# A change to a kernel

A Trainium2 kernel in raw Bass. Each change is traced through the code before it is run; then its result is given, and at the end why.

## The inputs

From the reference program:

~~~python
D_MODEL = 1024
BATCH = 1
SEQ = 512
DEPTH = 2
N_HEADS_A = 8
HEAD_DIM_A = 64
WIDTH_A = N_HEADS_A * HEAD_DIM_A
DILATED_PATTERNS = ((128, 1), (512, 4), (2048, 16))
N_POOL_GROUPS = 4
POOL_WINDOWS = (2, 4, 8, 16)
WIDTH_B = D_MODEL // 2
POOL_GROUP_DIM = WIDTH_B // N_POOL_GROUPS
MIX_WIDTH_EVEN = WIDTH_A + WIDTH_B
IN_WIDTH_EVEN = 3 * WIDTH_A + WIDTH_B
REL_BUCKETS = 32
REL_MAX_DISTANCE = 2048
N_HEADS_C = 4
INNER_C = 2 * D_MODEL
HEAD_DIM_C = INNER_C // N_HEADS_C
CONV_WIDTH = 4
QKV_BLOCK = 4
MLSTM_CHUNK = 64
D_FF = 256 * ((8 * D_MODEL // 3 + 255) // 256)
FFN_RESIDUAL = 0.5
RMS_EPS = 1e-6
N_EVEN = (DEPTH + 1) // 2
N_ODD = DEPTH // 2
kernel_name = 'hybrid_dilated_pool_mlstm_macaron'
~~~

The reference program's inputs, by name, type and shape:

~~~text
x: float32 [1, 512, 1024]
rel_bias: float32 [32, 8]
norm_gains: float32 [2, 3, 1024]
ffn_w_gate: float32 [2, 2, 1024, 2816]
ffn_w_up: float32 [2, 2, 1024, 2816]
ffn_w_down: float32 [2, 2, 2816, 1024]
ev_w_in: float32 [1, 1024, 2048]
ev_q_gain: float32 [1, 64]
ev_k_gain: float32 [1, 64]
ev_pool_w: float32 [1, 4, 128, 128]
ev_pool_scale: float32 [1, 512]
ev_w_out: float32 [1, 1024, 1024]
od_w_in: float32 [1, 1024, 4096]
od_conv_w: float32 [1, 4, 2048]
od_conv_b: float32 [1, 2048]
od_wq: float32 [1, 512, 4, 4]
od_wk: float32 [1, 512, 4, 4]
od_wv: float32 [1, 512, 4, 4]
od_w_gates: float32 [1, 6144, 8]
od_b_gates: float32 [1, 8]
od_skip: float32 [1, 2048]
od_out_gain: float32 [1, 2048]
od_w_out: float32 [1, 2048, 1024]
~~~

## The kernel

This version passes the check below. Parts that the changes do not touch are left out, as marked.

~~~python
import math
from contextlib import ExitStack
import numpy as np
import concourse.bass as bass
from concourse import mybir
F32 = mybir.dt.float32
F32R = mybir.dt.float32r
ACT = mybir.ActivationFunctionType
ALU = mybir.AluOpType
LOG_EXP = "natural_log_exp_and_others"
P = 128
T = 512
DM = 1024
KX = DM // P
# ... lines 15 to 17 left out
SLOTS = 4
KMAX = 8
EPS = 1e-6
HA, EA = 8, 64
NG = 4
WINDOWS = (2, 4, 8, 16)
PAD = 16
# ... lines 25 to 28 left out
HC = 4
INNER = 2 * DM
CT = INNER // P
HT_ = CT // HC
EC = INNER // HC
TAPS = 4
TT = T // P
Q_FFN = (0, 19, 32, 57)
Q_EIN, Q_EOUT = 13, 17
Q_OIN, Q_OOUT = 45, 53
# ... lines 39 to 43 left out
PAIRED = (0, 4, 1, 5, 2, 6, 3, 7)
GAIN_OF = (0, 2, 3, 5)
# ... lines 46 to 51 stand in the diff
K_ID, K_ONE, K_HS, K_MASK, K_FIX, K_SEL, K_ROW = 0, 128, 256, 384, 416, 480, 516
NCST = 521
# ... lines 54 to 100 left out
def core_items():
# ... lines 102 to 104 left out
    return {item: r for r, item in enumerate(items)}
def trunk(nc, xT, par_d, cst_d, hot_d, relb_d, w3_d, wgr_d, poolw_d, pick_d, gu_d, down_d, down2_d, ein_d, eout_d,
          oin_d, oout_d, skew_d, out_d):
    ctx = ExitStack()
    with ctx:
        def sb(name, shape, dt=F32):
# ... lines 111 to 116 stand in the diff
        PAR = sb("PAR", [P, NPAR])
        CST = sb("CST", [P, NCST])
        W3 = sb("W3", [P, 5, CT, 4])
        WP = sb("WP", [P, 2 * CT, 2 * HC])
        EPST = sb("EPST", [P, 1])
# ... lines 122 to 124 left out
        ACOL = sb("ACOL", [P, TT, HC])
# ... lines 126 to 129 left out
        TB = T * 4
        ring0 = region("ring", 2 * SLOTS * KMAX * P * 4)
        xr0 = region("x_region", 16 * TB)
        hr0 = region("h_region", 16 * TB)
        e0 = region("mixer_region", 35 * TB)
        tmp0 = region("tmp_region", 8 * TB)
        def at(name, shape, base, offset, dt=F32):
            return nc.alloc_sbuf_tensor_at(name, shape, dt, offset=base + offset)
        SB = KMAX * P * 4
        RING = at("RING", [P, 2 * SLOTS * KMAX * P], ring0, 0)
        RAW = [RING[:, 2 * s * KMAX * P:(2 * s + 1) * KMAX * P] for s in range(SLOTS)]
        LO = [at(f"LO{s}", [P, KMAX * P], ring0, 2 * s * SB, F32R) for s in range(SLOTS)]
        HI = [at(f"HI{s}", [P, KMAX * P], ring0, (2 * s + 1) * SB, F32R) for s in range(SLOTS)]
        TMP = at("TMP", [P, 8, T], tmp0, 0)
        XHL = at("XHL", [P, 2, KX, T], xr0, 0, F32R)
        XH, XL = XHL[:, 0], XHL[:, 1]
        HH = at("HH", [P, 8, T], hr0, 0, F32R)
# ... lines 147 to 153 left out
        SQB = at("SQB", [P, 8, T], e0, 8 * TB)
# ... lines 155 to 157 left out
        WSUM = at("WSUM", [P, 2, PAD + T], e0, 24 * TB + NG * (PAD + T) * 4)
        POOLW = at("POOLW", [P, NG, P], e0, 31 * TB)
        ROWH = at("ROWH", [P, T], tmp0, 5 * TB, F32R)
        ROWL = at("ROWL", [P, T], tmp0, 6 * TB, F32R)
        PICK = at("PICK", [P, 8 * P], e0, 32 * TB)
        PICKR = at("PICKR", [P, 8 * P], e0, 32 * TB, F32R)
# ... lines 164 to 178 stand in the diff
        VH = at("VH", [P, CT, T], e0, 0, F32R)
        VL = at("VL", [P, HT_, T], ring0, 6 * SB, F32R)
        VLAST = at("VLAST", [P, HT_, T], ring0, 6 * SB)[:, :, T - P:]
        BD = at("BD", [P, HT_, P], xr0, 12 * TB)
        SQX = at("SQX", [P, T], xr0, 15 * TB)
        SUMH = at("SUMH", [P, T], xr0, 13 * TB, F32R)
        SUML = at("SUML", [P, T], xr0, 14 * TB, F32R)
        SQY = at("SQY", [P, T], xr0, 21 * TB // 2)
# ... lines 187 to 197 left out
        DLO = at("DLO", [P, KMAX * P], tmp0, 4 * TB, F32R)
# ... lines 199 to 202 left out
        GT, SG, SR, HT = (TMP[:, 2 * i:2 * i + 2, :] for i in range(4))
        ident = CST[:, K_ID:K_ID + P]
        ones = CST[:, K_ONE:K_ONE + P]
        def par(col):
            return PAR[:, col:col + 1]
# ... lines 208 to 216 stand in the diff
        hi_ready, lo_ready, unit_done = sem("hi_ready"), sem("lo_ready"), sem("unit_done")
        bank_free = sem("bank_free")
# ... lines 219 to 222 left out
        small_ready = sem("small_ready")
        bias_ready, bias_sum, bias_staged = sem("bias_ready"), sem("bias_sum"), sem("bias_staged")
# ... lines 225 to 232 stand in the diff
            sem(n) for n in ("s_done", "s_shift", "p_exp", "p_inv", "p_ready", "pt_done", "pt_ready", "pv_done"))
        attn_hi, attn_lo, diff_ready, pool_mm, pool_hi, pool_lo = (
            sem(n) for n in ("attn_hi", "attn_lo", "diff_ready", "pool_mm", "pool_hi", "pool_lo"))
        tap0, conv_step, xc_ready, sz_ready, prep_ready = (
            sem(n) for n in ("tap0", "conv_step", "xc_ready", "sz_ready", "prep_ready"))
        gate_sum, gate_rows, fg_rows, fg_abs, log_rows = (
            sem(n) for n in ("gate_sum", "gate_rows", "fg_rows", "fg_abs", "log_rows"))
        a_rows, m_rows, rows_out, max_in, floor_in, sel_ready, a_turned, acol_ready = (
            sem(n) for n in ("a_rows", "m_rows", "rows_out", "max_in", "floor_in", "sel_ready", "a_turned",
# ... lines 242 to 247 stand in the diff
        num_done, den_abs, num_sq, ssq_step, tstd_ready, num_read = (
            sem(n) for n in ("num_done", "den_abs", "num_sq", "ssq_step", "tstd_ready", "num_read"))
# ... lines 250 to 264 left out
        ITEM = core_items()
# ... lines 266 to 279 left out
        SPREAD_BANK = (4, 5, 6, 7, 5, 4, 6, 7)
        def mix_bank(m):
            return 5 - m % 2
# ... lines 283 to 288 stand in the diff
            for r in range(ITEM[item] - 2, ITEM[item] + 1):
                eng.wait_ge(item_read[r % 3], r // 3 + 1)
# ... lines 291 to 323 left out
        block = ctx.enter_context(nc.Block())
        @block.sync
        def _(sp):
# ... lines 327 to 342 left out
            def block_ffn(f, q0, after):
# ... lines 344 to 386 left out
                if f == 2:
                    sp.dma_start(WGR[:].rearrange("p a c o n -> p (a c o n)"), wgr_d).then_inc(prep_in, 16)
                    keys = w3_d[:, 1].rearrange("(g m) c i -> g m (c i)", m=4)
                    for n in range(4):
                        sp.dma_start(WKR[:, n].rearrange("p c i -> p (c i)"),
                                     keys[:, n, :].unsqueeze(1).to_broadcast([P // 4, 4, 4 * CT])
                                     ).then_inc(prep_in, 16)
                for j in range(SLOTS if after is not None else 0):
                    load(q0 + NU // 4 + 2, j, after[j])
# ... lines 396 to 420 stand in the diff
            x_tile(0)
# ... lines 422 to 471 left out
        def _(pe):
            def unit(q, j, kt, hi, lo, order=None, ready=None, bank=None):
                bank = j if bank is None else bank
# ... lines 475 to 477 left out
            def products(j, bank, order, n0, n1, hi, lo, ready=None):
                for n in range(n0, n1):
# ... lines 480 to 485 left out
                    last = pe.matmul(PS[bank][:], LO[j][:, c], hi(k), start=False, stop=(n == len(order) - 1))
# ... lines 487 to 494 left out
            def start_of_stage(q, r):
                for n0, n1 in ((0, KX - 1), (KX - 1, KX)):
                    for j in range(2):
                        pe.wait_ge(lo_ready, 4 * q + j + 1)
                        pe.wait_ge(bank_free, 4 * q + j + 1)
                        products(j, j, x_order(r), n0, n1, xh, xl, x_tile_ready(r) if j == 0 else None)
                if r == 2:
# ... lines 502 to 508 stand in the diff
                    for j in range(2):
# ... lines 510 to 516 stand in the diff
                unit_with_norm(0, 0, 3)
            def unit_with_norm(q, r, j=2):
                pe.wait_ge(lo_ready, 4 * q + j + 1)
                pe.wait_ge(bank_free, 4 * q + j + 1)
# ... lines 521 to 536 left out
            def block_ffn(f, q0, r):
                base = 4 * q0
                def product(out, w_hi, w_lo, tokens, fresh=True, shares=False):
                    for k in range(4):
# ... lines 541 to 545 left out
                        last = pe.matmul(out, w_lo[:, c], both[:, 0, :], start=False, stop=(k == 3),
# ... lines 547 to 814 left out
            def odd_mixer():
# ... lines 816 to 818 left out
                def bank(item):
                    r = ITEM[item]
                    if r >= 3:
                        pe.wait_ge(item_read[r % 3], r // 3)
                    return PS[5 + r % 3]
                for u in range(4, 2 * CT):
                    unit(q0 + u // 4, u % 4, KX, xh, xl)
                    m, z = u - GATE_UNIT, u - CT
                    if 0 <= m < CT and m % 4 == 3:
# ... lines 828 to 830 left out
                        for n in (m - 2, m):
                            for g, (tokens, tile) in enumerate(((XC, n - 1), (XC, n), (XM, n - 1), (XM, n))):
                                last = pe.matmul(AUX[32 * g:32 * g + 2 * HC, :], WP[:, g // 2 * CT + tile, :],
# ... lines 834 to 839 left out
                    if z == 12:
                        pe.wait_ge(a_rows, 1)
                        for j in range(TT):
                            last = pe.transpose(PS[6][:, HC * j:HC * j + HC], TMP[0:HC, 4, j * P:j * P + P],
                                                ident[0:HC, 0:HC])
                        last.then_inc(a_turned, 1)
                def mean_square(h):
                    pe.wait_ge(den_abs, h + 1)
                    pe.wait_ge(ssq_step, 3 * h + 3)
# ... lines 849 to 857 stand in the diff
                        last = pe.matmul(ps[:, j * P:j * P + P], XM[:, HT_ * h + c, j * P:j * P + P],
                                         (BD if h % 2 else BD0)[:, c, :], start=True, stop=True)
                    last.then_inc(item_done, 1)
# ... lines 861 to 870 stand in the diff
                    for name, c in head_order(h):
# ... lines 872 to 879 left out
                    if h == 0:
                        pe.wait_ge(bank_free, 4 * Q_OOUT + 4)
                    one = SELR[:, HC:HC + 1].to_broadcast([P, P])
                    for j in range(PARTS):
                        pe.wait_ge(ptl_ready, PARTS * h + j + 1)
                        pth, ptl = PTH[:, PO[j]:PO[j + 1]], PTL[:, PO[j]:PO[j + 1]]
                        keys = slice(j * P, j * P + P)
# ... lines 887 to 924 left out
        def _(act):
            steps = [0]
            def link(ins):
                steps[0] += 1
                ins.then_inc(scalar_step, 1)
                act.wait_ge(scalar_step, steps[0])
            def split_hi(q, j, kt):
                act.wait_ge(weights_in[j], 16 * (q + 1))
                act.activation(HI[j][:, 0:kt * P], RAW[j][:, 0:kt * P], ACT.Copy).then_inc(hi_ready, 1)
# ... lines 934 to 1136 left out
            def even_mixer():
# ... lines 1138 to 1149 left out
                for n in range(12):
                    if n < 8:
                        act.wait_ge(bank_free, N_EIN + n + 5)
                        act.activation(SQB[:, n, :], QK[:, n, :], ACT.Square).then_inc(qk_sq, 1)
# ... lines 1154 to 1158 left out
                    if n == 7:
                        act.wait_ge(prep_in, 48)
# ... lines 1161 to 1169 stand in the diff
                        window_mean(0)
                def exponentials(st):
# ... lines 1172 to 1211 left out
                for m in range(8):
                    if m % 2:
                        act.wait_ge(bank_free, N_ATTN + m // 2 + 5)
# ... lines 1215 to 1221 left out
            def odd_mixer():
                def silu_conv(c):
                    act.wait_ge(conv_step, 3 * c + 3)
# ... lines 1225 to 1231 stand in the diff
                                       bias=PAR[rows, C_BG:C_BG + 1]).then_inc(gate_rows, 1)
                def log_sigmoid():
                    act.preload_act_table_set(LOG_EXP)
                    act.wait_ge(fg_rows, 1)
                    act.activation(TMP[0:HC, 3, :], PS[5][32:32 + HC, :], ACT.Abs).then_inc(fg_abs, 1)
# ... lines 1237 to 1248 stand in the diff
                        act.wait_ge(bank_free, 4 * (Q_OIN + lq) + j + 5)
                        if c < CT:
                            if c == 13:
                                act.wait_ge(prep_ready, 2)
                            act.activation(XC[:, c, :], XM[:, c, :], ACT.Identity, scale=par(C_CONV + 3 * CT + c),
# ... lines 1254 to 1261 stand in the diff
                            gates()
                        if c == CT + 9:
                            log_sigmoid()
                        if c == CT + 10:
# ... lines 1266 to 1268 left out
                            act.dma_start(skew_d[0:HC, 0:2, 0:T], TMP[0:HC, 2:4, :]).then_inc(rows_out, 16)
# ... lines 1270 to 1278 left out
                def square_numerator(h, c):
                    if h >= 0:
                        act.wait_ge(num_done, 5 * h + c + 1)
                        if c == 3:
                            act.wait_ge(ssq_step, 3 * h + 1)
                        act.activation((SQ[:], SQX[:], SQY[:], SQX[:])[c], PS[c][:], ACT.Square).then_inc(num_sq, 1)
# ... lines 1285 to 1288 left out
                def value_high(h, c):
# ... lines 1290 to 1295 stand in the diff
                def weight(h, j):
                    if h and j:
                        act.wait_ge(key_sum, (TT - 1) * (h - 1) + j)
                        if j == TT - 1:
# ... lines 1300 to 1302 left out
                    act.activation(WT[j], TMP[:, 6, j * P:], ACT.Exp, scale=-1.0,
                                   bias=ACOL[:, j, h:h + 1]).then_inc(wt_exp, 1)
                def product_high(h, j):
                    read_out(act, (h, "s", j))
                    act.activation(PTH[:, PO[j]:PO[j + 1]], WT[j], ACT.Copy).then_inc(pth_ready, 1)
# ... lines 1308 to 1319 stand in the diff
                    value_high(h, 2)
# ... lines 1321 to 1333 left out
                    y_high(h - 2, 3)
# ... lines 1335 to 1342 stand in the diff
                root(HC - 1)
                y_high(HC - 2, 2)
                y_high(HC - 2, 3)
                split_hi(Q_OOUT, 3, 8)
                for lq in range(4):
                    for j in range(SLOTS):
# ... lines 1349 to 1352 left out
                        if lq == 0:
# ... lines 1354 to 1356 left out
            act.activation(ATT[:, 0, 0:1], EPST[:], ACT.Copy)
            act.wait_ge(par_in, 16)
# ... lines 1359 to 1367 stand in the diff
                start_half(j, 0)
            start_tile(2)
# ... lines 1370 to 1391 left out
        def _(dve):
            steps = [0]
            def link(ins):
                steps[0] += 1
                ins.then_inc(vector_step, 1)
                dve.wait_ge(vector_step, steps[0])
            def split_lo(q, j, kt):
                dve.wait_ge(hi_ready, 4 * q + j + 1)
                dve.tensor_tensor(LO[j][:, 0:kt * P], RAW[j][:, 0:kt * P], HI[j][:, 0:kt * P].bitcast(F32),
                                  ALU.subtract).then_inc(lo_ready, 1)
# ... lines 1402 to 1760 left out
            def odd_mixer():
                def conv(c):
                    dve.wait_ge(tap0, c + 1)
                    for n, back in enumerate((1, 2, 3)):
                        if n:
                            dve.wait_ge(conv_step, 3 * c + n)
# ... lines 1767 to 1772 stand in the diff
                    link(dve.tensor_scalar(la, PS[5][32:32 + HC, :], 0.0, None, ALU.min))
                    dve.wait_ge(log_rows, 1)
                    link(dve.tensor_tensor(la, la, fg, ALU.subtract))
                    link(dve.tensor_tensor_scan(fg, ones[0:HC, 0:1].to_broadcast([HC, T]), la, 0.0, ALU.mult,
                                                ALU.add))
                    dve.tensor_tensor(la, PS[5][0:HC, :], fg, ALU.subtract).then_inc(a_rows, 1)
                    dve.wait_ge(a_rows, 1)
                    link(dve.tensor_tensor_scan(TMP[0:HC, 2, :], la, la, 0.0, ALU.max, ALU.max))
                    dve.tensor_tensor(fg, fg, TMP[0:HC, 2, :], ALU.add).then_inc(m_rows, 1)
                for lq in range(8):
                    for j in range(SLOTS):
                        c = 4 * lq + j
                        if c >= CT + 2:
                            dve.wait_ge(sz_ready, c - CT - 1)
                        scaled(Q_OIN + lq, j, XM[:, c, :] if c < CT else GT[:, c % 2, :])
                        if c == CT + 10:
# ... lines 1789 to 1796 stand in the diff
                                            PS[6][:, 0:TT * HC]).then_inc(acol_ready, 1)
                def item(h, name, c):
# ... lines 1799 to 1810 stand in the diff
                    link(dve.tensor_tensor(RSTD[:], RSTD[:], TMP[:, 7, :], ALU.max))
                    dve.scalar_tensor_tensor(RSTD[:], RSTD[:], EPS, RSTD[:], ALU.mult, ALU.mult).then_inc(den_ready, 1)
                def head_factor(h):
                    dve.wait_ge(den_ready, h + 1)
                    dve.wait_ge(column_sum, h + 1)
                    dve.scalar_tensor_tensor(RSTD[:], PS[4][:], 1.0 / EC, RSTD[:], ALU.mult,
                                             ALU.add).then_inc(factor_ready, 1)
                def scale_numerator(h, c):
                    if c == 0:
                        dve.wait_ge(tstd_ready, h + 1)
                    if h:
                        dve.wait_ge(y_pre, HT_ * (h - 1) + c + 1)
                    dve.scalar_tensor_tensor(TMP[:, 2 + c, :], PS[c][:], par(C_GAIN + HT_ * h + c), RSTD[:],
                                             ALU.mult, ALU.mult).then_inc(num_read, 1)
                def add_skip(h, c):
                    ch = HT_ * h + c
                    dve.wait_ge(num_read, ch + 1)
                    dve.scalar_tensor_tensor(XC[:, ch, :], XC[:, ch, :], par(C_SKIP + ch), TMP[:, 2 + c, :],
# ... lines 1829 to 1838 stand in the diff
                    dve.tensor_tensor(WT[j], ps[:, 0:T - P * j], WT[j], ALU.mult).then_inc(read, 1)
                def weighted_low(h, j):
                    dve.wait_ge(pth_ready, PARTS * h + j + 1)
                    dve.tensor_tensor(PTL[:, PO[j]:PO[j + 1]], WT[j], PTH[:, PO[j]:PO[j + 1]].bitcast(F32),
                                      ALU.subtract).then_inc(ptl_ready, 1)
                def add_keys(h, j):
                    if j > 1:
                        dve.wait_ge(key_sum, (TT - 1) * h + j - 1)
                    else:
                        dve.wait_ge(ptl_ready, PARTS * h + 1)
                    dve.wait_ge(item_read[ITEM[(h, "s", j)] % 3], ITEM[(h, "s", j)] // 3 + 1)
                    dve.tensor_tensor(WT[0][:, j * P:], WT[0][:, j * P:], WT[j], ALU.add).then_inc(key_sum, 1)
# ... lines 1851 to 1857 stand in the diff
                for j in range(1, TT):
                    weighted_low(0, j - 1)
                    weighted(0, j)
                for j in range(1, TT):
# ... lines 1862 to 1869 stand in the diff
                    value_low(h, 2)
# ... lines 1871 to 1882 left out
                    for j in range(1, TT):
                        add_keys(h, j)
                    add_skip(h - 1, 0)
# ... lines 1886 to 1901 stand in the diff
                split_lo(Q_OOUT, 3, 8)
                split_lo(Q_OOUT + 1, 0, 8)
# ... lines 1904 to 1910 left out
                for lq in range(1, 4):
                    for j in range(SLOTS):
                        out_tile(lq, j)
            dve.memset(EPST[:], EPS).then_inc(small_ready, 1)
            dve.wait_ge(par_in, 16)
# ... lines 1916 to 1924 stand in the diff
            new_x_tile(0, 2)
# ... lines 1926 to 1945 left out
        def _(pool):
            steps = [0]
            def link(ins):
                steps[0] += 1
                ins.then_inc(pool_step, 1)
                pool.wait_ge(pool_step, steps[0])
# ... lines 1952 to 2001 left out
            def gate_weights():
                pool.wait_ge(prep_in, 64)
                flat = [CT, 4, 2 * HC]
                for t in range(3):
                    last = pool.tensor_tensor(WGR[:, t], WGR[:, t], W3[:, t].unsqueeze(3).to_broadcast([P] + flat),
# ... lines 2007 to 2009 left out
                for n, t in enumerate((0, 2)):
# ... lines 2011 to 2013 left out
                    pool.tensor_tensor(out, out, WGR[:, t, :, 3, :], ALU.add).then_inc(prep_ready, 1)
            def joined_weights():
                pool.wait_ge(prep_in, 128)
                queries = W3[:, 0].unsqueeze(1).to_broadcast([P, 4, CT, 4])
                link(pool.tensor_tensor(QKP[:], WKR[:], queries, ALU.mult))
                for i in (0, 2):
# ... lines 2020 to 2035 stand in the diff
                    pool.wait_ge(den_ready, min(h + 1, HC - 1) + 1)
                pool.wait_ge(y_pre, n + 1)
                pool.wait_ge(sz_ready, n + 1)
                pool.tensor_tensor(XC[:, n, :], XC[:, n, :], SZ[:, n, :], ALU.mult).then_inc(y_ready, 1)
            def y_low(h, c):
                n = HT_ * h + c
                pool.wait_ge(yh_ready, n + 1)
                pool.tensor_tensor(YL[:, n, :], XC[:, n, :], YH[:, n, :].bitcast(F32),
                                   ALU.subtract).then_inc(yl_ready, 1)
            def causal(h, j):
# ... lines 2046 to 2052 stand in the diff
            for g in range(NG):
                pool_group(g)
            for n in range(N_POOL, N_POOL + 8):
                if n == N_POOL:
                    pool.wait_ge(lo_ready, N_POOL)
# ... lines 2058 to 2062 left out
            gate_weights()
            joined_weights()
# ... lines 2065 to 2070 stand in the diff
                for c in range(HT_ if h >= 2 else 0):
                    gated(h - 2, c)
                for j in range(TT):
# ... lines 2074 to 2079 stand in the diff
                for c in range(HT_):
                    y_low(h, c)
# ... lines 2082 to 2087 left out
def lay_out(a):
# ... lines 2089 to 2100 left out
    bias = np.zeros((P, 1), np.float32)
# ... lines 2102 to 2131 left out
~~~

## The check

Each version is built for the chip and then run in the instruction-level simulator with its race detector on. The run must end, and the outputs must be finite and agree with the reference within bounds. A version can fail by a data race, a semaphore race, a deadlock, NaN or inf, wrong values, a read of memory that it has not written, or a refusal by the build. The simulator fills memory that was never written with NaN and refuses most reads of bytes that still belong to an earlier tile. The race detector takes semaphore waits and drains, with what follows from them, as order. Queue order serves between TensorE's matmuls and transposes, except in the row-tile case below; on another engine it does not order a compute instruction's write after an earlier compute instruction's read, whatever the distance. It also counts as data races, when nothing orders them, two engines on one PSUM bank and 32-partition quadrant, reads included; two matmuls from different row tiles of one tiling mode into one bank and quadrant; and two Pool instructions in which different Q7 cores both read or both write the same 16 partitions, the cores being counted from each operand's start partition. A wait on an engine's compute instruction covers its earlier compute instructions. Most reads of SBUF or PSUM bytes last written under another tensor's name are refused, padding included.

## Change 1, to the kernel above

~~~diff
--- before.py
+++ after.py
@@ -46,6 +46,7 @@
 TH_ = T // 2
 GATE_UNIT = 8
 WARM = 12
+FIRST = 8
 SPREAD = (4, 0, 5, 1, 6, 2, 7, 3)
 C_NORM, C_CONV, C_CONVB, C_SKIP, C_GAIN, C_PSC, C_QG, C_KG, C_BG = 0, 48, 112, 128, 144, 160, 164, 165, 166
 NPAR = 167
@@ -111,6 +112,7 @@
             return ctx.enter_context(nc.sbuf_tensor(name, shape, dt))
         def sem(name):
             return ctx.enter_context(nc.semaphore(name))
+        x0 = -(-nc.sbuf_base // 32) * 32
         X = sb("X", [P, KX, T])
         RSTD = sb("RSTD", [P, T])
         SQ = sb("SQ", [P, T])
@@ -164,15 +166,19 @@
         WGR = at("WGR", [P, 3, CT, 4, 2 * HC], e0, 29 * TB)
         XM = at("XM", [P, CT, T], e0, 0)
         XC = at("XC", [P, CT, T], e0, CT * TB)
-        AM0 = at("AM0", [P, HT_, P], e0, 2 * CT * TB)
+        AMH0 = at("AMH0", [P, HT_, P], e0, 2 * CT * TB, F32R)
+        AML = at("AML", [P, HT_, P], e0, (2 * CT + 2) * TB, F32R)
         BD0 = at("BD0", [P, HT_, P], e0, (2 * CT + 1) * TB)
         WKR = at("WKR", [P, 4, CT, 4], e0, (2 * CT + 2) * TB)
         QKP = at("QKP", [P, 4, CT, 4], e0, (2 * CT + 2) * TB + TB // 2)
         YH = at("YH", [P, CT, T], e0, 0, F32R)
         YL = at("YL", [P, CT, T], e0, CT * TB, F32R)
         SZ = at("SZ", [P, CT, T], hr0, 0)
-        Q = at("Q", [P, HT_, T], xr0, 0)
-        AM = at("AM", [P, HT_, P], xr0, 4 * TB)
+        QH = at("QH", [P, HT_, T], xr0, 0, F32R)
+        QL = at("QL", [P, HT_, T], ring0, 4 * SB, F32R)
+        QT = at("QT", [P, HT_, P], xr0, 13 * TB)
+        KEYS = [at("KEYS0", [P, HT_, 2, T], x0, 0, F32R), at("KEYS1", [P, HT_, 2, T], ring0, 0, F32R)]
+        AMH1 = at("AMH1", [P, HT_, P], xr0, 4 * TB, F32R)
         PO = [0] + [sum(T - P * i for i in range(j)) for j in range(1, TT + 1)]
         PTL = at("PTL", [P, PO[TT]], xr0, 5 * TB, F32R)
         PTH = at("PTH", [P, PO[TT]], xr0, 8 * TB, F32R)
@@ -208,9 +214,9 @@
         BANKS = ctx.enter_context(nc.psum_tensor("BANKS", [P, 8, T], F32))
         PS = [BANKS[:, b, :] for b in range(8)]
         AUX = PS[4]
-        x_in = [sem(f"x_in{m}") for m in range(KX)]
+        moved = [sem(f"moved{m}") for m in range(KX)]
         half_in = [sem(f"half_in{j}") for j in range(2)]
-        warm_ready, start_hi, start_lo = sem("warm_ready"), sem("start_hi"), sem("start_lo")
+        high_made, low_made = sem("high_made"), sem("low_made")
         par_in, cst_in, hot_in, skew_out, skew_in, prep_in, out_done = (
             sem(n) for n in ("par_in", "cst_in", "hot_in", "skew_out", "skew_in", "prep_in", "out_done"))
         weights_in = [sem(f"weights_in{s}") for s in range(SLOTS)]
@@ -225,8 +231,8 @@
         row_hi, row_lo, pick_ready, half_done, half_free = (
             sem(n) for n in ("row_hi", "row_lo", "pick_ready", "half_done", "half_free"))
         mem_clear = sem("mem_clear")
-        qk_sq, qk_rows, row_std, row_rstd, qk_bcast, qk_normed = (
-            sem(n) for n in ("qk_sq", "qk_rows", "row_std", "row_rstd", "qk_bcast", "qk_normed"))
+        qk_sq, qk_rows, row_rstd, qk_bcast, qk_normed = (
+            sem(n) for n in ("qk_sq", "qk_rows", "row_rstd", "qk_bcast", "qk_normed"))
         window_sum, mean_ready = sem("window_sum"), sem("mean_ready")
         v_turned, v_ready = sem("v_turned"), sem("v_ready")
         s_done, s_shift, p_exp, p_inv, p_ready, pt_done, pt_ready, pv_done = (
@@ -242,6 +248,7 @@
                              "acol_ready"))
         bd_ready, item_done = sem("bd_ready"), sem("item_done")
         item_read = [sem(f"item_read{b}") for b in range(3)]
+        keys_in = sem("keys_in")
         key_sum, sum_high, sum_low = sem("key_sum"), sem("sum_high"), sem("sum_low")
         wt_exp, wt_ready = sem("wt_exp"), sem("wt_ready")
         vh_ready, pth_ready, ptl_ready = sem("vh_ready"), sem("pth_ready"), sem("ptl_ready")
@@ -283,6 +290,8 @@
         def read_out(eng, item):
             r = ITEM[item]
             eng.wait_ge(item_read[r % 3], r // 3 + 1)
+        keys_d = nc.dram_tensor("keys_dram", (CT - HT_, P, 2, T), F32R, kind="Internal").ap()
+        X_OUT, X_BACK, START = 32, 96, 2
         def head_rows(h, n):
             return skew_d[h, n, 0:T].unsqueeze(0).to_broadcast([P, T])
         def read_through(eng, item):
@@ -396,25 +405,34 @@
                     if f == 1 and j == 0:
                         first_pairs(2)
             def projection(q0, n, src, after):
+                sp.wait_ge(bank_free, 4 * q0 + 4)
+                for c in range(HT_):
+                    sp.dma_start(out_d[:, 2 * c:2 * c + 2, :], X[:, 2 * c:2 * c + 2, :]).then_inc(moved[c], 16)
                 with sp.Fori(1, n) as i:
                     for j in range(SLOTS):
                         load(q0 + i, j, src[i * 4 + j])
+                core_rows(q0 + n)
                 for j in range(SLOTS):
                     if j == 3:
-                        core_rows()
                         sp.wait_ge(num_done, 5 * HC)
                     load(q0 + n, j, after[j])
-            def core_rows():
+            def core_rows(q):
                 sp.wait_ge(rows_out, 16)
                 for h in range(HC):
                     if h:
                         sp.wait_ge(wt_exp, TT * h)
                     sp.dma_start(TMP[:, 6, :], head_rows(h, 0)).then_inc(max_in, 16)
+                    if h == HC - 1:
+                        sp.wait_ge(item_done, ITEM[(h - 1, "s", TT - 1)] + 1)
+                        for c in range(HT_):
+                            sp.dma_start(X[:, 2 * c:2 * c + 2, :],
+                                         out_d[:, 2 * c:2 * c + 2, :]).then_inc(moved[c], 16)
                     if h:
                         sp.wait_ge(den_ready, h)
                     sp.dma_start(TMP[:, 7, :], head_rows(h, 1)).then_inc(floor_in, 16)
+                sp.wait_ge(item_done, ITEM[(HC - 1, "s", TT - 1)] + 1)
             def x_tile(m):
-                sp.dma_start(X[:, m, :], xT[:, m, :]).then_inc(x_in[m], 16)
+                sp.dma_start(X[:, m, :], xT[:, m, :]).then_inc(moved[m], 16)
             def start_half(j, side):
                 cols = slice(4 * P * side, 4 * P * side + 4 * P)
                 sp.dma_start(RAW[j][:, cols], gu_d[0, j, :, cols]).then_inc(weights_in[j] if side else half_in[j], 16)
@@ -502,7 +520,7 @@
                     unit(q, 2, KX, xh, xl)
                 unit_with_norm(q, r, 3 if r == 2 else 2)
             def start_of_program():
-                pe.wait_ge(warm_ready, 1)
+                pe.wait_ge(mem_clear, 1)
                 for n in range(WARM):
                     pe.matmul(PS[7][:], HH[:, 0, 0:P], HH[:, 0, :], start=True, stop=True)
                 for n0, n1 in ((0, 2), (2, 4), (4, KX)):
@@ -510,7 +528,7 @@
                         if n0 == 4:
                             pe.wait_ge(lo_ready, j + 1)
                         elif n0 == 0:
-                            pe.wait_ge(start_lo, j + 1)
+                            pe.wait_ge(low_made, j + 1)
                             pe.wait_ge(bank_free, j + 1)
                         products(j, j, list(range(KX)), n0, n1, xh, xl, x_tile_ready(0) if j == 0 else None)
                 unit(0, 2, KX, xh, xl)
@@ -849,9 +867,14 @@
                     pe.matmul(PS[4][:], ones, SQ[:], start=True, stop=True).then_inc(column_sum, 1)
                 pe.wait_ge(acol_ready, 1)
                 def query(h, c):
-                    ps = bank((h, "q", c))
-                    pe.matmul(ps[:], (AM if h % 2 else AM0)[:, c, :], XC[:, HT_ * h + c, :], start=True,
-                              stop=True).then_inc(item_done, 1)
+                    ps, keys, high = bank((h, "q", c)), KEYS[h % 2][:, c], AMH1 if h % 2 else AMH0
+                    if h:
+                        pe.wait_ge(keys_in, 16 * HT_ * h)
+                    else:
+                        pe.wait_ge(low_made, START + CT - HT_ + c + 1)
+                    pe.matmul(ps[:], high[:, c, :], keys[:, 0, :], start=True, stop=False)
+                    pe.matmul(ps[:], high[:, c, :], keys[:, 1, :], start=False, stop=False)
+                    pe.matmul(ps[:], AML[:, c, :], keys[:, 0, :], start=False, stop=True).then_inc(item_done, 1)
                 def value(h, c):
                     ps = bank((h, "v", c))
                     for j in range(TT):
@@ -861,10 +884,16 @@
                 def score(h, j):
                     if j == 0:
                         read_through(pe, (h, "q", HT_ - 1))
-                    ps = bank((h, "s", j))
+                    ps, tile = bank((h, "s", j)), slice(j * P, j * P + P)
                     for c in range(HT_):
-                        last = pe.matmul(ps[:, 0:T - P * j], XC[:, HT_ * h + c, j * P:j * P + P], Q[:, c, j * P:],
-                                         start=(c == 0), stop=(c == HT_ - 1))
+                        if j == TT - 1:
+                            last = pe.matmul(ps[:, 0:P], XC[:, HT_ * h + c, tile], QT[:, c, :],
+                                             start=(c == 0), stop=(c == HT_ - 1))
+                            continue
+                        keys, qh, ql = KEYS[h % 2][:, c, :, tile], QH[:, c, j * P:], QL[:, c, j * P:]
+                        pe.matmul(ps[:, 0:T - P * j], keys[:, 0], qh, start=(c == 0), stop=False)
+                        pe.matmul(ps[:, 0:T - P * j], keys[:, 0], ql, start=False, stop=False)
+                        last = pe.matmul(ps[:, 0:T - P * j], keys[:, 1], qh, start=False, stop=(c == HT_ - 1))
                     last.then_inc(item_done, 1)
                 for h in range(HC):
                     pe.wait_ge(bd_ready, h + 1)
@@ -1161,9 +1190,7 @@
                         act.activation(PICKR[:], PICK[:], ACT.Copy).then_inc(pick_ready, 1)
                     if n == 8:
                         act.wait_ge(qk_rows, 1)
-                        act.activation(TMP[:, 4, :], PS[5][:], ACT.Ln, scale=1.0 / EA,
-                                       bias=EPST[:]).then_inc(row_std, 1)
-                        act.wait_ge(row_std, 1)
+                        link(act.activation(TMP[:, 4, :], PS[5][:], ACT.Ln, scale=1.0 / EA, bias=EPST[:]))
                         act.activation(TMP[:, 4, :], TMP[:, 4, :], ACT.Exp, scale=-0.5).then_inc(row_rstd, 1)
                         act.wait_ge(row_rstd, 1)
                         act.activation(ROWH[:], TMP[:, 4, :], ACT.Copy).then_inc(row_hi, 1)
@@ -1225,7 +1252,7 @@
                     act.activation(XC[:, c, :], XC[:, c, :], ACT.Silu).then_inc(xc_ready, 1)
                 def gates():
                     act.wait_ge(gate_sum, CT // 4)
-                    act.wait_ge(mem_clear, 1)
+                    act.wait_ge(mem_clear, 2)
                     for g in range(4):
                         rows = slice(32 * g, 32 * g + 2 * HC)
                         act.activation(TMP[rows, 2, :], AUX[rows, :], ACT.Identity,
@@ -1237,12 +1264,21 @@
                     act.wait_ge(fg_abs, 1)
                     link(act.activation(TMP[0:HC, 3, :], TMP[0:HC, 3, :], ACT.Exp, scale=-1.0))
                     act.activation(TMP[0:HC, 3, :], TMP[0:HC, 3, :], ACT.Ln, bias=ones[0:HC, 0:1]).then_inc(log_rows, 1)
-                def read(h, name, c, out, **kw):
-                    r = ITEM[(h, name, c)]
+                def keys_high_part(i):
+                    n = (i + HT_) % CT
+                    if i < CT:
+                        act.wait_ge(xc_ready, n + 1)
+                        act.wait_ge(moved[n % HT_], X_OUT + 16 * (i // HT_))
+                        act.activation(KEYS[0][:, n % HT_, 0, :], XC[:, n, :], ACT.Copy).then_inc(high_made, 1)
+                def keys_out(i):
+                    if 1 <= i <= CT - HT_:
+                        act.wait_ge(low_made, START + i)
+                        act.dma_start(keys_d[i - 1].bitcast(F32), KEYS[0][:, (i - 1) % HT_].bitcast(F32)).then_inc(moved[(i - 1) % HT_], 16)
+                def query_high_part(h, c):
+                    r = ITEM[(h, "q", c)]
                     act.wait_ge(item_done, r + 1)
-                    ins = act.activation(out, PS[5 + r % 3][:], ACT.Copy, **kw)
-                    ins.then_inc(item_read[r % 3], 1)
-                    return r
+                    act.activation(QH[:, c, :], PS[5 + r % 3][:], ACT.Copy).then_inc(high_made, 1)
+                    act.activation(QT[:, c, :], PS[5 + r % 3][:, T - P:], ACT.Copy).then_inc(high_made, 1)
                 for lq in range(8):
                     for j in range(SLOTS):
                         c = 4 * lq + j
@@ -1254,8 +1290,11 @@
                                            bias=par(C_CONVB + c)).then_inc(tap0, 1)
                         else:
                             act.activation(SZ[:, c - CT, :], GT[:, c % 2, :], ACT.Silu).then_inc(sz_ready, 1)
-                        if c < 2 * CT - 1:
+                        if c < 2 * CT - SLOTS:
                             split_hi(Q_OIN + lq + 1, j, 8)
+                        if c >= FIRST:
+                            keys_out(c - FIRST)
+                            keys_high_part(c - FIRST)
                         if 1 <= c <= CT:
                             silu_conv(c - 1)
                         if c == CT + 7:
@@ -1290,6 +1329,7 @@
                     r = ITEM[(h, "v", c)]
                     act.wait_ge(item_done, r + 1)
                     act.activation(VH[:, HT_ * h + c, 0:T - P], PS[5 + r % 3][:, 0:T - P], ACT.Copy).then_inc(vh_ready, 1)
+                    act.activation(VLAST[:, c, :], PS[5 + r % 3][:, T - P:], ACT.Copy).then_inc(vh_ready, 1)
                 def sum_high_part(h):
                     act.wait_ge(key_sum, (TT - 1) * (h + 1))
                     act.activation(SUMH[:], WT[0], ACT.Copy).then_inc(sum_high, 1)
@@ -1308,12 +1348,12 @@
                 for h in range(HC):
                     for c in range(HT_):
                         square_numerator(h - 1, c)
-                    read(h, "q", 0, Q[:, 0, :])
-                    read(h, "q", 1, Q[:, 1, :])
+                    query_high_part(h, 0)
+                    query_high_part(h, 1)
                     value_high(h, 0)
                     denominator(h - 1)
-                    read(h, "q", 2, Q[:, 2, :])
-                    read(h, "q", 3, Q[:, 3, :])
+                    query_high_part(h, 2)
+                    query_high_part(h, 3)
                     act.wait_ge(max_in, 16 * (h + 1))
                     value_high(h, 1)
                     root(h - 1)
@@ -1335,8 +1375,11 @@
                     for j in range(1, PARTS):
                         product_high(h, j)
                     sum_high_part(h)
+                split_hi(Q_OOUT, 0, 8)
+                split_hi(Q_OOUT, 1, 8)
                 for c in range(HT_):
                     square_numerator(HC - 1, c)
+                split_hi(Q_OOUT, 2, 8)
                 denominator(HC - 1)
                 y_high(HC - 2, 0)
                 y_high(HC - 2, 1)
@@ -1359,9 +1402,9 @@
             def start_half(j, side):
                 cols = slice(4 * P * side, 4 * P * side + 4 * P)
                 act.wait_ge(weights_in[j] if side else half_in[j], 16)
-                act.activation(HI[j][:, cols], RAW[j][:, cols], ACT.Copy).then_inc(hi_ready if side else start_hi, 1)
+                act.activation(HI[j][:, cols], RAW[j][:, cols], ACT.Copy).then_inc(hi_ready if side else high_made, 1)
             def start_tile(m):
-                act.wait_ge(x_in[m], 16)
+                act.wait_ge(moved[m], 16)
                 gain_tile(0, m)
             for j in range(2):
                 start_tile(j)
@@ -1767,6 +1810,12 @@
                         dve.scalar_tensor_tensor(XC[:, c, back:], XM[:, c, 0:T - back],
                                                  par(C_CONV + (TAPS - 1 - back) * CT + c), XC[:, c, back:],
                                                  ALU.mult, ALU.add).then_inc(conv_step, 1)
+                def keys_low_part(i):
+                    n = (i + HT_) % CT
+                    dve.wait_ge(high_made, START + i + 1)
+                    keys = KEYS[0][:, n % HT_]
+                    dve.tensor_tensor(keys[:, 1, :], XC[:, n, :], keys[:, 0, :].bitcast(F32),
+                                      ALU.subtract).then_inc(low_made, 1)
                 def gate_rows_m():
                     fg, la = TMP[0:HC, 3, :], TMP[0:HC, 4, :]
                     dve.wait_ge(fg_abs, 1)
@@ -1789,8 +1838,10 @@
                             gate_rows_m()
                         if 1 <= c <= CT:
                             conv(c - 1)
-                        if c < 2 * CT - 1:
+                        if c < 2 * CT - SLOTS:
                             split_lo(Q_OIN + lq + 1, j, 8)
+                        if FIRST <= c < FIRST + CT:
+                            keys_low_part(c - FIRST)
                         if c == CT + 12:
                             dve.wait_ge(a_turned, 1)
                             dve.tensor_copy(ACOL[:].rearrange("p j h -> p (j h)"),
@@ -1799,12 +1850,11 @@
                     r = ITEM[(h, name, c)]
                     dve.wait_ge(item_done, r + 1)
                     return PS[5 + r % 3], item_read[r % 3]
-                def squares(h):
-                    for n, other in enumerate((SQX[:], SQY[:], SQX[:])):
-                        dve.wait_ge(num_sq, 4 * h + n + 2)
-                        if n:
-                            dve.wait_ge(ssq_step, 3 * h + n)
-                        dve.tensor_tensor(SQ[:], SQ[:], other, ALU.add).then_inc(ssq_step, 1)
+                def squares(h, n):
+                    dve.wait_ge(num_sq, 4 * h + n + 2)
+                    if n:
+                        dve.wait_ge(ssq_step, 3 * h + n)
+                    dve.tensor_tensor(SQ[:], SQ[:], (SQX[:], SQY[:], SQX[:])[n], ALU.add).then_inc(ssq_step, 1)
                 def denominator(h):
                     dve.wait_ge(den_abs, h + 1)
                     dve.wait_ge(floor_in, 16 * (h + 1))
@@ -1829,10 +1879,13 @@
                                              ALU.mult, ALU.add).then_inc(y_pre, 1)
                 def value_low(h, c):
                     ps, read = item(h, "v", c)
-                    dve.wait_ge(vh_ready, HT_ * h + c + 1)
+                    dve.wait_ge(vh_ready, 2 * (HT_ * h + c) + 2)
                     dve.tensor_tensor(VL[:, c, 0:T - P], ps[:, 0:T - P], VH[:, HT_ * h + c, 0:T - P].bitcast(F32),
-                                      ALU.subtract)
-                    dve.tensor_copy(VLAST[:, c, :], ps[:, T - P:]).then_inc(read, 1)
+                                      ALU.subtract).then_inc(read, 1)
+                def query_low(h, c):
+                    ps, read = item(h, "q", c)
+                    dve.wait_ge(high_made, START + CT + 2 * (HT_ * h + c) + 2)
+                    dve.tensor_tensor(QL[:, c, :], ps[:], QH[:, c, :].bitcast(F32), ALU.subtract).then_inc(read, 1)
                 def weighted(h, j):
                     dve.wait_ge(wt_ready, TT * h + j + 1)
                     ps, read = item(h, "s", j)
@@ -1851,7 +1904,11 @@
                 def sum_low_part(h):
                     dve.wait_ge(sum_high, h + 1)
                     dve.tensor_tensor(SUML[:], WT[0], SUMH[:].bitcast(F32), ALU.subtract).then_inc(sum_low, 1)
+                query_low(0, 0)
+                query_low(0, 1)
                 value_low(0, 0)
+                query_low(0, 2)
+                query_low(0, 3)
                 for c in range(1, HT_):
                     value_low(0, c)
                 weighted(0, 0)
@@ -1862,8 +1919,14 @@
                     add_keys(0, j)
                 sum_low_part(0)
                 for h in range(1, HC):
-                    squares(h - 1)
+                    squares(h - 1, 0)
+                    query_low(h, 0)
+                    query_low(h, 1)
                     value_low(h, 0)
+                    squares(h - 1, 1)
+                    query_low(h, 2)
+                    squares(h - 1, 2)
+                    query_low(h, 3)
                     denominator(h - 1)
                     value_low(h, 1)
                     head_factor(h - 1)
@@ -1886,16 +1949,23 @@
                     sum_low_part(h)
                     for c in range(1, HT_):
                         add_skip(h - 1, c)
-                squares(HC - 1)
+                split_lo(Q_OOUT, 0, 8)
+                split_lo(Q_OOUT, 1, 8)
+                for n in range(3):
+                    squares(HC - 1, n)
+                split_lo(Q_OOUT, 2, 8)
                 denominator(HC - 1)
                 head_factor(HC - 1)
                 def out_tile(lq, j):
+                    if lq < 2:
+                        dve.wait_ge(moved[PAIRED[4 * lq + j] // 2], X_BACK)
                     residual_add(Q_OOUT + lq, j, 4 * (lq % 2) + j, 1.0, OUT_BANKS[j] if lq == 0 else None)
                     if lq >= 2:
                         new_x_tile(5, 4 * (lq % 2) + j)
                     split_lo(Q_OOUT + lq + 1, j, 8)
                     if lq >= 2:
                         forms_behind(3, 4 * (lq % 2) + j)
+                dve.wait_ge(moved[0], X_BACK)
                 residual_add(Q_OOUT, 0, 0, 1.0, OUT_BANKS[0])
                 for c in range(HT_):
                     scale_numerator(HC - 1, c)
@@ -1916,9 +1986,9 @@
             dve.tensor_scalar(QG[:], par(C_QG), EA ** -0.5, None, ALU.mult).then_inc(bank_free, SLOTS)
             def start_half(j, side):
                 cols = slice(4 * P * side, 4 * P * side + 4 * P)
-                dve.wait_ge(hi_ready if side else start_hi, j + 1)
+                dve.wait_ge(hi_ready if side else high_made, j + 1)
                 dve.tensor_tensor(LO[j][:, cols], RAW[j][:, cols], HI[j][:, cols].bitcast(F32),
-                                  ALU.subtract).then_inc(lo_ready if side else start_lo, 1)
+                                  ALU.subtract).then_inc(lo_ready if side else low_made, 1)
             for j in range(2):
                 new_x_tile(0, j)
                 start_half(j, 0)
@@ -2020,16 +2090,28 @@
                     last = pool.tensor_tensor(QKP[:, :, :, i], QKP[:, :, :, i], QKP[:, :, :, i + 1], ALU.add)
                 link(last)
                 link(pool.tensor_tensor(QKP[:, :, :, 0], QKP[:, :, :, 0], QKP[:, :, :, 2], ALU.add))
+                high = W3[:, 0].bitcast(F32R)
                 link(pool.tensor_scalar(W3[:, 3].rearrange("p c n -> p n c"), QKP[:, :, :, 0], EC ** -0.5, None, ALU.mult))
+                link(pool.tensor_copy(high, W3[:, 3]))
+                link(pool.tensor_tensor(W3[:, 1], W3[:, 3], high.bitcast(F32), ALU.subtract))
             def block_diagonals(h):
                 if h:
-                    pool.wait_ge(item_done, ITEM[(h - 2, "v", HT_ - 1) if h > 1 else (0, "q", 0)] + 1)
+                    pool.wait_ge(item_done, ITEM[(h - 1, "q", HT_ - 1)] + 1)
                 mask = CST[:, K_MASK:K_MASK + 32].unsqueeze(1).unsqueeze(3).to_broadcast([P, HT_, 32, 4])
-                for t, block in ((3, AM if h % 2 else AM0), (2, BD if h % 2 else BD0)):
+                for t, block in zip((0, 1, 2), (AMH1, AML, BD) if h % 2 else (AMH0, AML, BD0)):
                     w = W3[:, t, HT_ * h:HT_ * h + HT_, :].unsqueeze(2).to_broadcast([P, HT_, 32, 4])
                     out = block[:].rearrange("p c (g o) -> p c g o", g=32)
                     last = pool.tensor_tensor(out, w, mask, ALU.mult)
                 last.then_inc(bd_ready, 1)
+            def keys_back(h):
+                if h > 1:
+                    pool.wait_ge(keys_in, 16 * HT_ * (h - 1))
+                    pool.wait_ge(item_done, ITEM[(h - 2, "s", TT - 1)] + 1)
+                for c in range(HT_):
+                    if h == 1:
+                        pool.wait_ge(unit_done, 4 * Q_OOUT - SLOTS + c // 2 + 1)
+                        pool.wait_ge(moved[c], X_OUT + 16)
+                    pool.dma_start(KEYS[h % 2][:, c], keys_d[HT_ * (h - 1) + c]).then_inc(keys_in, 16)
             def gated(h, c):
                 n = HT_ * h + c
                 if c == 0:
@@ -2046,7 +2128,7 @@
                 pool.wait_ge(wt_exp, TT * h + j + 1)
                 pool.affine_select(WT[j][:, 0:P], WT[j][:, 0:P], pattern=[[1, P]], compare_op=ALU.is_ge, fill=0.0,
                                    base=0, channel_multiplier=-1).then_inc(wt_ready, 1)
-            pool.memset(HH[:, 0, :].bitcast(F32), 1.0).then_inc(warm_ready, 1)
+            pool.memset(HH[:, 0, :].bitcast(F32), 1.0).then_inc(mem_clear, 1)
             block_ffn(0, 1)
             pool.memset(U[:, :, 0:PAD], 0.0)
             link(pool.memset(WSUM[:, :, 0:PAD], 0.0))
@@ -2065,6 +2147,7 @@
             pool.wait_ge(gate_sum, 1)
             pool.memset(TMP[:, 2, :], 0.0).then_inc(mem_clear, 1)
             block_diagonals(0)
+            keys_back(1)
             for h in range(HC):
                 if h + 1 < HC:
                     block_diagonals(h + 1)
@@ -2074,6 +2157,8 @@
                     causal(h, j)
                     if h >= 2:
                         y_low(h - 2, j)
+                if h + 2 < HC:
+                    keys_back(h + 2)
             for h in (HC - 2, HC - 1):
                 for c in range(HT_):
                     gated(h, c)
~~~

### Trace

**Step 1. Hunks in order.**
- `FIRST = 8`; `x0` records X's address.
- AM0/AM become AMH0, AMH1, AML (F32R). Q becomes QH, QL (ring slot 2), QT (xr0 13 TB). KEYS0 lies on X, KEYS1 on ring slots 0 and 1.
- `x_in`→`moved`; `warm_ready`→`mem_clear`; `start_hi/lo`→`high_made/low_made`; `row_std`→`link`; new `keys_in`, `keys_d`.
- SP: X goes to `out_d` and returns in `core_rows`; Q_OOUT loads move after `core_rows`.
- PE: query is three F32R products; score has three for j<3 and one F32 for j=3.
- ACT: gates wait for 2; keys high part, keys out, query high part, VLAST; splits of Q_OOUT moved.
- DVE: keys low, query low, squares one at a time, waits on `moved`.
- Pool: high/low W3, three diagonals, `keys_back`.

**Step 2. Do the merged counters still mean one thing?** `high_made` is raised only by ACT: 2 at the start, 16 keys (18), then two per query tile. DVE waits `START + i + 1`, then `START + CT + 2*(HT_*h+c)+2`; for (0,0) that is 20, QH and QT both done. `low_made` is raised only by DVE, 2 then 16. Query (0,0) waits 2+16-4+0+1 = 15, which is key i=12, n=(12+4)%16=0. That is the right tile. `mem_clear` is Pool only: 1 for the warm memset, 2 for TMP, which gates now await.

**Step 3. `moved[c]`, c=0..3.** x_tile gives 16 and X out gives 32. `keys_out(i)` for i=1..12 adds three times 16, reaching 80, and the return gives 96. Could two increments be in flight together? `keys_high_part(i)` waits `X_OUT + 16 * (i // HT_)`: i=0 needs 32, i=4 needs 48 (key 0, sent by `keys_out(1)`), i=12 needs 80. Each later DMA follows a wait for the earlier one. The return follows (2,"s",3), which follows `low_made` 18 and so every wait for 80. The counts are ordered.

**Step 4. X's bytes.** SP waits `bank_free` 4·45+4 = 184. With the four initial increments, that is 180 drained units, all before Q_OIN, if the unseen call passes Q_OIN (n=8 then lands on Q_OOUT=53). X [P,8,512] is 16 KiB; KEYS0 [P,4,2,512] is 16 KiB. ACT writes over X only after `moved` 32 and after unit drains that depend on the X tiles. DVE's low part follows ACT's high part. The return waits for (2,"s",3), the last use of KEYS0, and X is again written under its own name. `out_tile` waits 96 on `PAIRED[...]//2`; `residual_add`'s tile choice is left out, but `PAIRED[0]`=0 fits `moved[0]`.

**Step 5. Keys loop.** At c=8, n=4 was made by silu at c=5; at c=19, n=15 was made at c=16; at c=20..23, n=0..3. ACT at c needs DVE's key of c-1 (`low_made, START + i`), and DVE at c-1 needs only ACT's steps up to c-1. No cycle arises. `keys_d[i-1]` is tile n-4, matching `keys_d[HT_ * (h - 1) + c]`.

**Step 6. `keys_back`.** h=1 waits `unit_done` 209 for c=0,1 and 210 for c=2,3. Units 208 and 209 hold ring slots 0 and 1, and each key tile is 4096 bytes, half a slot. It also waits `moved[c]` 48. h=2 waits `keys_in` 64 and (0,"s",3): KEYS0 is free, and every outgoing DMA is behind that item through step 3. h=3 waits 128 and (1,"s",3). Query waits 64, 128, 192. A Pool-queue DMA into F32R counts as a cast, which the Trainium skill (DMA: Bandwidth & Descriptors) confines to GpSimd; it is on GpSimd here. ACT's outgoing copy bitcasts both sides to F32, so no cast is asked of HWDGE.

**Step 7. Ring reuse.** QL fills slot 2 and VL slot 3. Q_OOUT loads of slots 0..2 follow item (3,"s",3), after which KEYS1 and QL are dead; slot 3 also waits `num_done` 20. Splits for c<28 cover stages up to 52, then slots 0,1,2,3 of stage 53 follow in order on both ACT and DVE. ACT's split 0 needs SP to have passed `den_ready` 3, which DVE gave in iteration h=3. No circle there.

**Step 8. Value and query read-out.** ACT now reads the bank twice, and DVE waits `2 * (HT_*h+c) + 2` before reading it, then raises `item_read`. So ACT and DVE never share the bank at once, and PE's reuse is behind both. VLAST over head h-1's values: ACT first passes `num_done` 5(h-1)+4. DVE's `value_low(h,0)` moved ahead of squares 1 and 2, but `vh_ready` carries the same order. `read_through` on (h,"q",3) covers QH, QL and, through DVE's wait, QT.

**Step 9. QT and SUMH share xr0 13 TB.** SUMH(h) follows all key sums, and the last add waits for the read-out of (h,"s",3), so QT has been read. The other direction: QT(h+1,0) waits for item (h+1,"q",0), while ACT's squares have awaited only four of the five numerator products. Is PE's SUMH product ahead of that item? The printed loop puts the numerators at the end of each head's body; the SUMH lines themselves are left out. On the printed structure it is ordered.

**Step 10. Squares split apart.** `mean_square(h-1)` needs `ssq_step` 3h, and squares 2 now follows `query_low(h,2)`. Does PE issue q2 before it? The place of the call is left out. It already needs `den_abs`, which ACT gives after v0, so a call after v1 would serve and a call between v0 and q2 would hang. Nothing printed shows the latter. ACT's c==3 wait needs only squares 0, which precedes the query reads on DVE.

**Step 11. Weights and diagonals.** `high` is written into W3[:,0] after its last Pool read is linked; W3[:,1] is the remainder; W3[:,2] still feeds BD. AML at 34 TB, one TB long, covers WKR and QKP, whose last reads are linked before `block_diagonals(0)`. It is single-buffered, and the new wait on (h-1,"q",3) covers its readers and head h-2's use of AMH and BD. PE awaits `bd_ready` before reading. Operands of each new product are both F32R, or both F32 for j=3; the score widths are 512, 384, 256 and 128, with start only at c=0. The split keeps high·high, high·low and low·high, so precision holds.

**Step 12. Weighing.** No printed line fails. The riskiest new access is QT over SUMH, closed by PE order under `item_done`; next is the place of `mean_square`. Both rest on left-out lines. The forecast is that the version passes, with a hang as the likelier alternative.

Verdict before the run: it passes the check (chance of passing: 75 in 100).

### Result

The version passed the check.

## Why change 1 passed

A near version read memory that it had not written, or went out of bounds:

~~~text
RuntimeError: Attempt to read data for sbuf tensor STAGE0_93 (id: 67) accessed memory that's potentially conflicting with
  - KEYS0_91 (line 139, 
~~~

From that version to this one (the hunks that bear on the fault; 10 others are left out):

~~~diff
--- before.py
+++ after.py
@@ -179,5 +179,4 @@
         QT = at("QT", [P, HT_, P], xr0, 13 * TB)
         KEYS = [at("KEYS0", [P, HT_, 2, T], x0, 0, F32R), at("KEYS1", [P, HT_, 2, T], ring0, 0, F32R)]
-        STAGE = [at("STAGE0", [P, HT_, 2, T], x0, 0), at("STAGE1", [P, HT_, 2, T], ring0, 0)]
         AMH1 = at("AMH1", [P, HT_, P], xr0, 4 * TB, F32R)
         PO = [0] + [sum(T - P * i for i in range(j)) for j in range(1, TT + 1)]
@@ -292,8 +291,6 @@
             r = ITEM[item]
             eng.wait_ge(item_read[r % 3], r // 3 + 1)
-        keys_d = nc.dram_tensor("keys_dram", (CT - HT_, P, 2, T), F32, kind="Internal").ap()
-        def moves(h):
-            return 32 if h == 1 else 48 if h == 3 else 96
-        X_OUT, X_BACK = 32, 112
+        keys_d = nc.dram_tensor("keys_dram", (CT - HT_, P, 2, T), F32R, kind="Internal").ap()
+        X_OUT, X_BACK, START = 32, 96, 2
         def head_rows(h, n):
             return skew_d[h, n, 0:T].unsqueeze(0).to_broadcast([P, T])
@@ -415,17 +412,10 @@
                     for j in range(SLOTS):
                         load(q0 + i, j, src[i * 4 + j])
-                core_moves(q0 + n)
+                core_rows(q0 + n)
                 for j in range(SLOTS):
                     if j == 3:
                         sp.wait_ge(num_done, 5 * HC)
                     load(q0 + n, j, after[j])
-            def keys_back(h, c):
-                sp.dma_start(STAGE[h % 2][:, c], keys_d[HT_ * (h - 1) + c]).then_inc(moved[c + HT_ * (h % 2)], 16)
-            def core_moves(q):
-                for c in range(HT_):
-                    if c % 2 == 0:
-                        sp.wait_ge(unit_done, 4 * q - SLOTS + c // 2 + 1)
-                    sp.wait_ge(moved[c], X_OUT + 16)
-                    keys_back(1, c)
+            def core_rows(q):
                 sp.wait_ge(rows_out, 16)
                 for h in range(HC):
@@ -433,12 +423,10 @@
                         sp.wait_ge(wt_exp, TT * h)
                     sp.dma_start(TMP[:, 6, :], head_rows(h, 0)).then_inc(max_in, 16)
-                    if h:
+                    if h == HC - 1:
                         sp.wait_ge(item_done, ITEM[(h - 1, "s", TT - 1)] + 1)
                         for c in range(HT_):
-                            if h + 1 < HC:
-                                keys_back(h + 1, c)
-                            else:
-                                sp.dma_start(X[:, 2 * c:2 * c + 2, :],
-                                             out_d[:, 2 * c:2 * c + 2, :]).then_inc(moved[c], 16)
+                            sp.dma_start(X[:, 2 * c:2 * c + 2, :],
+                                         out_d[:, 2 * c:2 * c + 2, :]).then_inc(moved[c], 16)
+                    if h:
                         sp.wait_ge(den_ready, h)
                     sp.dma_start(TMP[:, 7, :], head_rows(h, 1)).then_inc(floor_in, 16)
@@ -1285,6 +1273,6 @@
                 def keys_out(i):
                     if 1 <= i <= CT - HT_:
-                        act.wait_ge(keys_low, i)
-                        act.dma_start(keys_d[i - 1], STAGE[0][:, (i - 1) % HT_]).then_inc(moved[(i - 1) % HT_], 16)
+                        act.wait_ge(low_made, START + i)
+                        act.dma_start(keys_d[i - 1].bitcast(F32), KEYS[0][:, (i - 1) % HT_].bitcast(F32)).then_inc(moved[(i - 1) % HT_], 16)
                 def query_high_part(h, c):
                     r = ITEM[(h, "q", c)]
@@ -2116,4 +2104,13 @@
                     last = pool.tensor_tensor(out, w, mask, ALU.mult)
                 last.then_inc(bd_ready, 1)
+            def keys_back(h):
+                if h > 1:
+                    pool.wait_ge(keys_in, 16 * HT_ * (h - 1))
+                    pool.wait_ge(item_done, ITEM[(h - 2, "s", TT - 1)] + 1)
+                for c in range(HT_):
+                    if h == 1:
+                        pool.wait_ge(unit_done, 4 * Q_OOUT - SLOTS + c // 2 + 1)
+                        pool.wait_ge(moved[c], X_OUT + 16)
+                    pool.dma_start(KEYS[h % 2][:, c], keys_d[HT_ * (h - 1) + c]).then_inc(keys_in, 16)
             def gated(h, c):
                 n = HT_ * h + c
~~~

The risky place is the key round trip. ACT and DVE write the split keys under `KEYS0`, a DMA sends them to DRAM, and another brings them back for PE to read as F32R.

The near version made `keys_d` F32 and moved the bytes through an F32 alias. Its only printed read of that alias is `act.dma_start(keys_d[i - 1], STAGE[0][:, (i - 1) % HT_])`. `KEYS[0]` had written those bytes, and the message names this pair: a read for `STAGE0` conflicting with `KEYS0`. The deciding rule is the check's: most reads of SBUF or PSUM bytes last written under another tensor's name are refused, this DMA's read among them. The near version's waits did not help, since the fault lies in the name.

The passing line reads `KEYS[0][:, (i - 1) % HT_].bitcast(F32)`, a view of the writing tensor. Both sides are bitcast, so ACT's queue does no cast. The return, `pool.dma_start(KEYS[h % 2][:, c], keys_d[HT_ * (h - 1) + c])`, writes under the name PE reads. Its F32R destination counts as a cast, which the Trainium skill (DMA: Bandwidth & Descriptors) allows from GpSimd only. In the near version the return into `STAGE` would have put PE's `KEYS` reads under the wrong name as well (not run).

Order holds through `moved`, `low_made` and `keys_in`, together with `high_made`, `unit_done` and `item_done`.

On a chip. No chip run of this version is shown, and a pass in the simulator leaves that open.

The trace in hindsight. The forecast was right. Step 6 came closest: it described both DMA directions and closed the cast question, with waits 209, 210, 64, 128 and 192 that recount correctly. Yet it never asked under which name `keys_out` reads bytes written as `KEYS0`, the point on which the near version failed; step 4 considered names only for X.

One detail of step 4 is false but harmless: it calls (2,"s",3) the last use of `KEYS0`, yet `score` at j=3 reads `XC` and `QT`, so the last read of `KEYS0` is in (2,"s",2) and the wait is only later than it need be. 

Step 9 rested on left-out SUMH lines and step 10 on the unseen place of the `mean_square` call. Step 4 leaned on an unseen `projection` argument and on the tile choice in `residual_add`. The pass settles these three for the simulator: no race over QT and SUMH, no hang from the split squares, and X returned in time.

To carry over. When a change moves data between DRAM and SBUF through a second tensor laid on the same bytes, check for each read that the last write used that same name; a bitcast of the writing tensor keeps the name, and a DMA whose destination is passed as F32R needs GpSimd, which `keys_out` avoids here by bitcasting both of its F32R sides to F32.
